# A change to a kernel

A Trainium2 kernel in Tile for eight cores. Each change is traced through the code before it is run; then its result is given, and at the end why.

## The inputs

From the reference program:

~~~python
D_MODEL = 1024
BATCH = 1
SEQ = 512
DEPTH = 2
ROPE_THETA = 10000.0
NORM_EPS = 1e-6
Q_BLOCK = 128
NEG_INF = -1e30
N_BRANCHES = 3
DIFF_HEADS = 4
DIFF_HEAD_DIM = 64
DIFF_V_DIM = 2 * DIFF_HEAD_DIM
DIFF_WIDTH = DIFF_HEADS * DIFF_V_DIM
DIL_PATTERNS = ((128, 1), (512, 4), (2048, 16))
DIL_HEADS = 4
DIL_HEAD_DIM = 64
DIL_WIDTH = DIL_HEADS * DIL_HEAD_DIM
MLA_HEADS = 8
MLA_NOPE_DIM = 64
MLA_ROPE_DIM = 32
MLA_V_DIM = 64
MLA_Q_LORA = 768
MLA_KV_LORA = 256
MLA_WIDTH = MLA_HEADS * MLA_V_DIM
MLP_HIDDEN = 4 * D_MODEL
IN_COLS = (2 * DIFF_HEADS * 2 * DIFF_HEAD_DIM + DIFF_WIDTH
           + len(DIL_PATTERNS) * 3 * DIL_HEADS * DIL_HEAD_DIM
           + MLA_Q_LORA + MLA_KV_LORA + MLA_ROPE_DIM
           + N_BRANCHES * D_MODEL)
kernel_name = "hybrid_gated_diff_dilated_mla_encoder"
_drawn_inputs = setup_float32
def setup_float32(seed: int = 0) -> dict:
    key = jax.random.key(0)
    ks = jax.random.split(key, 20)
    def nrm(k, shape, fan_in):
        return jax.random.normal(k, shape, jnp.float32) * (fan_in ** -0.5)
    def gain(k, shape):
        return 1.0 + 0.05 * jax.random.normal(k, shape, jnp.float32)
    return {
        "x": jax.random.normal(ks[0], (BATCH, SEQ, D_MODEL), jnp.float32),
        "w_in": nrm(ks[1], (DEPTH, D_MODEL, IN_COLS), D_MODEL),
        "b_gate": 0.01 * jax.random.normal(ks[2], (DEPTH, N_BRANCHES, D_MODEL), jnp.float32),
        "g_mix": gain(ks[3], (DEPTH, D_MODEL)),
        "diff_lambda": 0.1 * jax.random.normal(ks[4], (DEPTH, 4, DIFF_HEAD_DIM), jnp.float32),
        "g_diff": gain(ks[5], (DEPTH, DIFF_V_DIM)),
        "g_cq": gain(ks[6], (DEPTH, MLA_Q_LORA)),
        "g_ckv": gain(ks[7], (DEPTH, MLA_KV_LORA)),
        "w_uq": nrm(ks[8], (DEPTH, MLA_Q_LORA, MLA_HEADS * (MLA_NOPE_DIM + MLA_ROPE_DIM)), MLA_Q_LORA),
        "w_ukv": nrm(ks[9], (DEPTH, MLA_KV_LORA, MLA_HEADS * (MLA_NOPE_DIM + MLA_V_DIM)), MLA_KV_LORA),
        "w_o_diff": nrm(ks[10], (DEPTH, DIFF_WIDTH, D_MODEL), DIFF_WIDTH),
        "w_o_dil": nrm(ks[11], (DEPTH, DIL_WIDTH, D_MODEL), DIL_WIDTH),
        "w_o_mla": nrm(ks[12], (DEPTH, MLA_WIDTH, D_MODEL), MLA_WIDTH),
        "w_out": nrm(ks[13], (DEPTH, D_MODEL, D_MODEL), D_MODEL),
        "g_mlp": gain(ks[14], (DEPTH, D_MODEL)),
        "w_up": nrm(ks[15], (DEPTH, D_MODEL, MLP_HIDDEN), D_MODEL),
        "w_down": nrm(ks[16], (DEPTH, MLP_HIDDEN, D_MODEL), MLP_HIDDEN),
        "g_final": gain(ks[17], (D_MODEL,)),
    }
def setup_float32(seed=0):
    import zlib
    import numpy as np
    out = dict(_drawn_inputs(seed))
    spreads = {}
    factors = {'b_gate': 8.0, 'g_cq': 8.0, 'g_ckv': 8.0}
    for name, (base, spread) in spreads.items():
        noise = np.random.default_rng([zlib.crc32(name.encode()), seed]).standard_normal(out[name].shape)
        drawn = base * np.exp(spread * noise) if base else spread * noise
        out[name] = jnp.asarray(drawn.astype(out[name].dtype))
    for name, factor in factors.items():
        out[name] = (out[name] * factor).astype(out[name].dtype)
    return out
def setup_inputs():
    return {k: jnp.asarray(v).astype(jnp.bfloat16) for k, v in setup_float32(0).items()}
~~~

## The kernel

This version passes the check below. Parts that the changes do not touch are left out, as marked.

~~~python
import math
import ml_dtypes
import numpy as np
import concourse.bass as bass
from concourse import mybir
BF = mybir.dt.bfloat16
F32 = mybir.dt.float32
FH = mybir.dt.float16
I32 = mybir.dt.int32
ALU = mybir.AluOpType
AF = mybir.ActivationFunctionType
AX = mybir.AxisListType
# ... lines 13 to 21 left out
def _tables():
# ... lines 23 to 29 left out
    own = np.array([[4 * n + 2 * hf + c for c in range(2) for n in range(128)] for hf in range(2)])
    a = f64[None, :, None] * own[:, None, :]
    t["ropeo"] = np.stack([np.cos(a), np.sin(a)], 2).astype(np.float16)
    t["ropeq"] = (0.125 * np.stack([np.cos(a), np.sin(a)], 2)).astype(np.float16)
# ... lines 34 to 64 left out
def kernel(tc, ins, outs):
# ... lines 66 to 78 left out
    ):
        pe_half = nc.tensor.partition_id() % 2
        OWN = nc.tensor.snap(pe_half * 32)
# ... lines 82 to 211 left out
        def load_tables():
# ... lines 213 to 215 left out
            ropeq = cT["ropeq"] = cp.tile([128, 2, 256], FH, name="ropeq")
            dma(ropeq[:], tabs["ropeq"][bass.ds(half, 1)].rearrange("o p a n -> p (o a) n"))
# ... lines 218 to 220 left out
            ropeqk = cT["ropeqk"] = cp.tile([128, 2, 256], FH, name="ropeqk")
            dma(ropeqk[0:64], tabs["ropeq"][bass.ds(half, 1), 0:64].rearrange("o p a n -> p (o a) n"))
            dma(ropeqk[64:128], tabs["ropeo"][bass.ds(half, 1), 64:128].rearrange("o p a n -> p (o a) n"))
# ... lines 224 to 233 left out
        g0 = cp.tile([128, 16], F32, name="g0")
        gv = cp.tile([128, 40], F32, name="gv")
        def first_vector():
            gp = ps("rp", BF)
            nc.tensor.transpose(gp[:, 0:16], vec0[:], idb[0:16, 0:16])
            nc.vector.tensor_copy(g0[:], gp[:, 0:16])
# ... lines 240 to 246 left out
        def late_vectors():
# ... lines 248 to 259 left out
            for l in range(2):
                li = 0.8 - 0.6 * math.exp(-0.3 * l)
                nc.vector.scalar_tensor_tensor(
                    nlam[:, l:l + 1], lexp[:, l, 1:2], -li, lexp[:, l, 0:1], op0=ALU.add, op1=ALU.subtract
# ... lines 264 to 268 left out
        def rsqrt(a, shape, nm):
            y = ap.tile(shape, F32, name="rs_y", tag="rs_y" + nm)
            if shape[-1] <= 4:
                nc.gpsimd.tensor_tensor(y[:], a, mhalf[0:shape[0], 0:shape[1]], op=ALU.pow)
                return y
            t = ap.tile(shape, F32, name="rs_t", tag="rs_t" + nm)
            nc.vector.tensor_scalar(
                y[:].bitcast(I32), a.bitcast(I32), -0.5, MAGIC, op0=ALU.mult, op1=ALU.add
            )
            for _ in range(2):
                nc.vector.tensor_tensor(t[:], y[:], y[:], op=ALU.mult)
                nc.vector.scalar_tensor_tensor(t[:], t[:], -0.5, a, op0=ALU.mult, op1=ALU.mult)
                nc.vector.scalar_tensor_tensor(y[:], t[:], 1.5, y[:], op0=ALU.add, op1=ALU.mult)
            return y
# ... lines 283 to 285 left out
        def sent(cc, n, srcs):
            still.append((cc, n, srcs))
        def settle():
            for cc, n, srcs in still:
                cc.wait_inc(cc.sems[-1], n * nc.gpsimd.remote_dma_broadcast_local_sem_inc, acquire_for_writing=srcs,
                            block_collective=True)
            still.clear()
        def ag_send(cc, tiles, src, q, s0=0):
            return cc.remote_dma_broadcast_einops(
                tiles[q][:], src[:, 2 * q:2 * q + 2, :].rearrange("p b n -> p (b n)"),
                remote_sem=cc.sems[s0 + q], local_sem=cc.sems[-1], repeat="R p f -> S p R f")
        def alltoall(dst, src, stream, n=1):
            with tc.collective(replica_groups=G, shared_outs=[dst], sems=n, stream=stream) as cc:
                inc = cc.remote_dma_broadcast_einops(dst, src, remote_sem=cc.sems[0], rearrange="R p S f -> S p R f")
                cc.wait_inc(cc.sems[0], inc, acquire=[dst])
# ... lines 301 to 304 left out
            return tiles[k // 2][:, :, bass.ds(off + b, 32)].rearrange("p r (c j) -> p c r j", c=2)
        def clear(p_):
            nc.tensor.matmul(p_, onesb[:, 0:p_.shape[0]], zz[:, 0:p_.shape[1]], start=True, stop=False)
        b2 = cp.tile([128, 256], FH, name="b2")
        k2 = cp.tile([128, 256], FH, name="k2")
        k1 = cp.tile([128, 256], FH, name="k1")
        k0 = cp.tile([128, 512], FH, name="k0")
        nc.vector.memset(k0[64:128, :], 0.0)
        nc.vector.memset(b2[64:128, :], 0.0)
        nc.vector.memset(k2[64:128, :], 0.0)
        nc.vector.memset(k1[0:64, :], 0.0)
        osend = ap.tile([128, 8, 64], FH, name="osend")
        nc.vector.memset(osend[64:128], 0.0)
        ptags = ["pj", "sc", "tp"]
        ss = ap.tile([128, 4], F32, name="ss")
        junk = ap.tile([128, 1024], BF, name="junk", tag="fd")
        junk2 = ap.tile([128, 1024], BF, name="junk2", tag="fe")
        wcg = ap.tile([128, 2, 8, 128], BF, name="wcg", tag="mT")
        def turned(diags, dt, dst, scale, qs, engs):
            for q in qs:
                if diags is None:
                    p_ = ps(ptags[q % 3], dt)
                    pv = [p_[:, 0:512], p_[:, 512:1024]]
                else:
                    pv = [ps(ptags[(2 * q + j) % 3], dt)[:] for j in range(2)]
                for j in range(2):
                    b = 2 * q + j
                    for i in range(4):
                        o_ = pv[j][:, i * 128:(i + 1) * 128]
                        i_ = xall[i][:, b * 128:(b + 1) * 128]
                        if diags is None:
                            nc.tensor.transpose(o_, i_, idb[:])
                        else:
                            nc.tensor.matmul(o_, i_, diags[i][:], start=True, stop=True)
                for j in range(2):
                    b = 2 * q + j
                    o_ = hview(dst, b).rearrange("p r (c j) -> p r c j", c=4)
                    i_ = pv[j].rearrange("p (r j c) -> p r c j", r=8, c=4)
                    sc = g0[:, b:b + 1] if scale else 1.0
                    if engs[b] == "A":
                        nc.scalar.activation(o_, i_, AF.Copy, scale=sc)
                    elif scale:
                        nc.vector.tensor_scalar(o_, i_, sc, None, op0=ALU.mult)
                    else:
                        nc.vector.tensor_copy(o_, i_)
        def warm_up(n, tag="o"):
            p_ = ps(tag)
            for _ in range(n):
                nc.tensor.matmul(p_[:], onesb[:], zz[:], start=True, stop=True)
        xT = [ap.tile([128, 8, 128], BF, name="xT", tag=f"ag{q}") for q in range(4)]
        hn0 = ag_tiles("agn")
        dgs = [ap.tile([128, 128], FH, name="xdg", tag=f"xdg{i}") for i in range(4)]
        csend0 = ap.tile([128, 8, 64], F32, name="csend", tag="fa")
        crecv0 = ap.tile([128, 8, 64], F32, name="crecv", tag="fc")
        def first_stage():
            load_vecs()
# ... lines 361 to 377 stand in the diff
            for k in range(8):
                nc.vector.scalar_tensor_tensor(wcg[:, 1, k], W[0]["wc"][:, k], g0[:, k:k + 1], wcg[:, 0, k],
                                               op0=ALU.mult, op1=ALU.subtract)
# ... lines 381 to 387 stand in the diff
                turned(dgs, F32, hn0, True, range(2 * i, 2 * i + 2), "AAVVAAVV")
            alltoall(crecv0[:], csend0[:], "c0", 40)
        with tc.manual_schedule(engines={mybir.EngineType.DVE, mybir.EngineType.Pool}):
            first_stage()
        x = ap.tile([128, 8, 64], F32, name="x", tag="x", bufs=2)
        def own_tokens():
            xp = ps("tp", BF)
            for b in range(8):
                nc.tensor.transpose(xp[:, b * 64:(b + 1) * 64], xrow[:, b * 128:(b + 1) * 128], idb[0:64, 0:64])
            nc.vector.tensor_copy(x[:].rearrange("p b (c j) -> p b c j", c=4),
                                  xp[:, 0:512].rearrange("p (b j c) -> p b c j", b=8, c=4))
            pre.part(0, 8)
            late_vectors()
        R = slice(64, 96)
        def spread(cols, n, rows=False):
            d = ap.tile([64, n, 64], F32, name="spd", tag=f"spd{n}", bufs=2)
            src, dv_ = idb[0:64, 0:64], [d[:, i] for i in range(n)]
            if rows:
                src = src.rearrange("p (j c) -> p c j", c=4)
                dv_ = [v.rearrange("p (c j) -> p c j", c=4) for v in dv_]
            for i in range(n):
                nc.vector.tensor_scalar(dv_[i], src, cols[:, i:i + 1], None, op0=ALU.mult)
            def finish():
                p_ = ps("o")
                nc.tensor.matmul(p_[:, 0:64 * n], onesf[0:64, :], d[:].rearrange("p a b -> p (a b)"), start=True, stop=True)
                return p_[:, 0:64 * n].rearrange("p (a b) -> p a b", a=n)
            return finish
        class Pre:
            def __init__(self, x, gcol, lo):
                self.x, self.gcol, self.lo = x, gcol, lo
                self.hi = ap.tile([128, 8, 64], FH, name="hi", tag="hsend")
                if lo:
                    self.lw = ap.tile([128, 8, 64], FH, name="lw", tag="lo")
                else:
                    self.sq = ap.tile([128, 8, 64], BF, name="sq", tag="sq")
                    self.sp = ps("o")
                    self.rsn = ap.tile([128, 8, 64], F32, name="rsn")
            def part(self, b0, b1):
                bs = slice(b0, b1)
                g = bc(g0[:, self.gcol + b0:self.gcol + b1], 64)
# ... lines 428 to 437 stand in the diff
            def own_stats(self):
                ms = ap.tile([64, 1], F32, name="ms")
                nc.vector.tensor_scalar(ms[:], self.ssx[:] if self.lo else self.sp[0:64, 0:1], 1.0 / 1024, 1e-6,
                                        op0=ALU.mult, op1=ALU.add)
                rc = rsqrt(ms[:], [64, 1], "a")
                self.em = ap.tile([64, 1], F32, name="em")
                nc.vector.tensor_scalar(self.em[:], ms[:], 1e-6, None, op0=ALU.mult)
                self.rows = spread(rc, 1, self.lo)
            def own_rows(self):
                rp = self.rows()
                if self.lo:
                    self.rs = rp[:, 0, :]
                else:
                    rs = ap.tile([128, 64], F32, name="rs")
                    nc.vector.tensor_copy(rs[:], rp[:, 0, :])
                    self.rs = rs[:]
            def stats(self):
                self.own_rows()
                with tc.collective(replica_groups=G, shared_outs=[self.rsn[:]], sems=1, stream="r") as cc:
                    inc = cc.remote_dma_broadcast_einops(self.rsn[:], self.rs, remote_sem=cc.sems[0], repeat="R p f -> S p R f")
                    cc.wait_inc(cc.sems[0], inc, acquire=[self.rsn[:]])
            def normed(self):
                self.h = h = ap.tile([128, 8, 64], FH, name="h", tag="hn")
                for q in range(2):
                    bs = slice(4 * q, 4 * q + 4)
                    nc.gpsimd.tensor_tensor(h[:, bs], self.hi[:, bs], bcm(self.rs, 4), op=ALU.mult)
                hn = [ap.tile([128, 8, 128], FH, name="agn", tag=f"agn{q}") for q in range(4)]
                with tc.collective(replica_groups=G, shared_outs=[t[:] for t in hn], sems=5, stream="hn") as cc:
                    for q in range(4):
                        inc = ag_send(cc, hn, h, q)
                    for q in range(4):
                        cc.wait_inc(cc.sems[q], inc, acquire=[hn[q][:]])
                sent(cc, 4, [h[:]])
                return hn
            def factors(self):
                rso = ap.tile([128, 2, 8, 16], F32, name="rso")
                nc.scalar.activation(rso[:], self.rsn[:, :, bass.ds(AOWN, 32)].rearrange("p r (c j) -> p c r j", c=2), AF.Copy)
                return self.rsn[:].rearrange("p r n -> p (r n)"), rso[:].rearrange("p c r j -> p (c r j)")
        def mla_c(l, pre, ht):
            w = W[l]
            cps = ps("pj")
            for k in range(8):
                nc.tensor.matmul(cps[:], w["wc"][:, k], hview(ht, k), start=(k == 0), stop=(k == 7))
            csend = ap.tile([128, 8, 64], F32, name="csend", tag="fa")
            nc.scalar.activation(csend[:].rearrange("p b n -> p (b n)"), cps[:], AF.Copy)
            crecv = ap.tile([128, 8, 64], F32, name="crecv", tag="fc")
            alltoall(crecv[:], csend[:], "c1")
            return crecv
        def mla_k(l, pre):
            krp = ps("tp")
            wkr = W[l]["wkr"]
            nc.scalar.activation(wkr[:, :, 32:48], wkr[:, :, 16:32], AF.Copy)
            nc.scalar.activation(wkr[:, :, 48:64], wkr[:, :, 0:16], AF.Copy)
            wkr = W[l]["wkr"]
# ... lines 492 to 497 stand in the diff
            rs = pre.rs
            kt1 = ap.tile([128, 64], F32, name="kt1")
            kt2 = ap.tile([128, 64], F32, name="kt2")
            nc.vector.tensor_tensor(kt1[R], krp[R, 0:64], ropem[R, 0], op=ALU.mult)
            nc.vector.tensor_tensor(kt2[R], krp[96:128, 0:64], ropem[R, 1], op=ALU.mult)
            kr = ap.tile([128, 64], F32, name="kr")
            nc.vector.tensor_tensor(kr[R], kt1[R], kt2[R], op=ALU.add)
            krs = ap.tile([32, 2, 64], FH, name="krs")
            if pre.lo:
                nc.vector.tensor_tensor(kr[R], kr[R], rs[R], op=ALU.mult)
                nc.vector.tensor_copy(krs[:, 0], kr[R])
                krh = ap.tile([128, 64], F32, name="krh")
                nc.vector.tensor_copy(krh[R], krs[:, 0])
                nc.vector.tensor_tensor(krs[:, 1], kr[R], krh[R], op=ALU.subtract)
            else:
                nc.vector.tensor_tensor(krs[:, 0], kr[R], rs[R], op=ALU.mult)
            return krs
        def mla_sq(l, crecv):
            prec = l == 0
            c3 = crecv[:]
            csq = ap.tile([128, 8, 64], F32 if prec else BF, name="csq", tag="fd" if prec else "sq")
            nc.scalar.activation(csq[:], c3, AF.Square)
            go_after(crecv[0:1, 0, 0:1], "A", lambda: load[l]("wo"))
            wuq = W[l]["wuq"]
            nc.scalar.activation(wuq[:, :, 96:112], wuq[:, :, 80:96], AF.Copy)
            nc.scalar.activation(wuq[:, :, 112:128], wuq[:, :, 64:80], AF.Copy)
            cg = ap.tile([128, 8, 64], F32, name="cg", tag="fa")
            nc.vector.tensor_tensor(cg[:], c3, bc(gv[:, 24 + 8 * l:32 + 8 * l], 64), op=ALU.mult)
            return csq, cg
        def mla_norm(l, csq, cg, em):
            prec = l == 0
            sp = ps("o")
            on = onesf[:, 0:1] if prec else onec[:]
            if prec:
                css = ap.tile([128, 2, 64], F32, name="css")
                nc.vector.reduce_sum(css[:, 0], csq[:, 0:6].rearrange("p b n -> p n b"), axis=AX.X)
                nc.vector.reduce_sum(css[:, 1], csq[:, 6:8].rearrange("p b n -> p n b"), axis=AX.X)
                for i in range(2):
                    nc.tensor.matmul(sp[0:64, i:i + 1], css[:, i], on, start=True, stop=True)
            else:
                for b in range(8):
                    i = b // 6
                    nc.tensor.matmul(sp[0:64, i:i + 1], csq[:, b], on, start=(b in (0, 6)), stop=(b in (5, 7)))
            mc = ap.tile([64, 2], F32, name="msc")
            nc.vector.scalar_tensor_tensor(mc[:, 0:1], sp[0:64, 0:1], 1.0 / 768, em[:], op0=ALU.mult, op1=ALU.add)
            nc.vector.scalar_tensor_tensor(mc[:, 1:2], sp[0:64, 1:2], 1.0 / 256, em[:], op0=ALU.mult, op1=ALU.add)
            return spread(rsqrt(mc[:], [64, 2], "c"), 2)
        def mla_norm2(l, rows, cg):
            prec = l == 0
            rs = rows()
            ch = ap.tile([128, 8, 64], FH, name="ch", tag="ch")
            tgt = ap.tile([128, 8, 64], F32, name="cf", tag="fb") if prec else ch
            nc.vector.tensor_tensor(tgt[:, 6:8], cg[:, 6:8], bcm(rs[:, 1], 2), op=ALU.mult)
            nc.vector.tensor_tensor(tgt[:, 0:6], cg[:, 0:6], bcm(rs[:, 0], 6), op=ALU.mult)
            terms, tiles = [ch], [ag_tiles()]
            if prec:
                cl = ap.tile([128, 8, 64], FH, name="cl", tag="lo")
                nc.vector.tensor_copy(ch[:], tgt[:])
                nc.vector.tensor_tensor(cl[:], tgt[:], ch[:], op=ALU.subtract)
                terms.append(cl)
                tiles.append(ag_tiles("al"))
            return terms, tiles
        def mla_send(l, terms, tiles, krs):
            nr = 64 * len(terms)
            krr = ap.tile([32, 8, 128], FH, name="krr", tag="krr")
# ... lines 563 to 573 stand in the diff
            sent(cc, len(flat) + 1, [t[:] for t in terms] + [krs[:]])
            return krv
        def mla_qkv(l, tiles, krv):
            w = W[l]
            prec = l == 0
            wuq = w["wuq"]
            nt = 2 if prec else 1
            mq = ap.tile([128, 2, 512], FH, name="mq")
            kc = ap.tile([128, 2, 512], FH, name="kc")
            mvx = ap.tile([128, 512], FH, name="mvx")
            for i in range(nt):
                nc.gpsimd.tensor_copy(kc[R, i].rearrange("p (r n) -> p r n", r=8), krv[:, :, i * 64:(i + 1) * 64])
            go_after(krv[0:1, 0, 0:1], "P", lambda: load[l]("second"))
            kvp = ps("pj")
            for i in range(2 * nt):
                nc.tensor.matmul(kvp[:], w["wkv"][:, i % 2], hview(tiles[i // 2], 6 + i % 2), start=(i == 0), stop=(i == 2 * nt - 1))
            nc.scalar.activation(kc[0:64, 0], kvp[0:64], AF.Copy)
            nc.scalar.activation(mvx[64:128], kvp[64:128], AF.Copy)
            qp = ps("pj")
            for i in range(6 * nt):
                nc.tensor.matmul(qp[:], wuq[:, i % 6], hview(tiles[i // 6], i % 6), start=(i == 0), stop=(i == 6 * nt - 1))
            sc = 96.0 ** -0.5
            nc.scalar.activation(mq[0:64, 0], qp[0:64], AF.Copy, scale=sc)
            qt1 = ap.tile([128, 512], F32, name="qt1", tag="fc")
            qt2 = ap.tile([128, 512], F32, name="qt2", tag="fe")
            nc.vector.tensor_tensor(qt1[R], qp[R], ropemq[R, 0], op=ALU.mult)
            nc.vector.tensor_tensor(qt2[R], qp[96:128], ropemq[R, 1], op=ALU.mult)
            if prec:
                qf = ap.tile([128, 512], F32, name="qf", tag="fb")
                nc.vector.tensor_tensor(qf[R], qt1[R], qt2[R], op=ALU.add)
                nc.vector.tensor_tensor(kc[0:64, 1], kvp[0:64], kc[0:64, 0], op=ALU.subtract)
                nc.vector.scalar_tensor_tensor(mq[0:64, 1], qp[0:64], sc, mq[0:64, 0], op0=ALU.mult, op1=ALU.subtract)
                nc.gpsimd.tensor_copy(mq[R, 0], qf[R])
                nc.gpsimd.tensor_tensor(mq[R, 1], qf[R], mq[R, 0], op=ALU.subtract)
            else:
                nc.vector.tensor_tensor(mq[R, 0], qt1[R], qt2[R], op=ALU.add)
            return mq, kc, mvx
        def scaled(pp, nt, rsv):
            xs = ap.tile([128, 512], FH, name="rp_x", bufs=5)
            nc.vector.tensor_tensor(xs[:, 0:nt], pp[:, 0:nt], rsv, op=ALU.mult)
            return xs
        def plain(pp, nt):
            xs = ap.tile([128, 512], FH, name="rp_x", bufs=5)
            nc.scalar.activation(xs[:, 0:nt], pp[:, 0:nt], AF.Copy)
            return xs
        def pre_rot(xs, nt, ctab, stab, np_=128):
            t1 = ap.tile([128, 512], FH, name="rp_1", tag="rp_1", bufs=3)
            t2 = ap.tile([128, 512], FH, name="rp_2", bufs=3)
            nc.gpsimd.tensor_tensor(t1[0:np_, 0:nt], xs[0:np_, 0:nt], ctab, op=ALU.mult)
            nc.vector.tensor_tensor(t2[0:np_, 0:nt], xs[0:np_, 0:nt], stab, op=ALU.mult)
            return t1, t2
        def rot(t12, nt, outs_, np_=128, tag="rp"):
            t1, t2 = t12
            rp = ps(tag)
            nc.tensor.matmul(rp[0:np_, 0:nt], cT["idh"][0:np_, 0:np_], t1[0:np_, 0:nt], start=True, stop=False)
            nc.tensor.matmul(rp[0:np_, 0:nt], cT["perm"][0:np_, 0:np_], t2[0:np_, 0:nt], start=False, stop=True)
            for dst, rows in outs_:
                nc.scalar.activation(dst, rp[rows, 0:nt], AF.Copy)
        def layer(l, x, pre, ht):
# ... lines 633 to 637 left out
            perm, idh, ropen, ropeq, ropek0, ropeqk, mask0, mask12 = (
                cT[k][:] for k in ("perm", "idh", "ropen", "ropeq", "ropek0", "ropeqk", "mask0", "mask12"))
            wl = w["wl"]
            os4 = osend[:].rearrange("p s (a c j) -> p s a c j", a=2, c=2)
            def proj(cols, rhs_fn, n, m=128, tag="pj"):
                p_ = ps(tag)
                for k in range(8):
                    nc.tensor.matmul(p_[0:m, 0:n], cols(k), rhs_fn(k), start=(k == 0), stop=(k == 7))
                return p_
            def pair(i):
                return lambda k: wl[:, k, i:i + 2, :].rearrange("p a d -> p (a d)")
            own = lambda k: hcls(hn, k, OWN)
# ... lines 650 to 652 left out
            dk = ap.tile([128, 512], FH, name="dk")
            dq = ap.tile([128, 256], FH, name="dq")
            b1 = ap.tile([128, 256], FH, name="b1")
# ... lines 656 to 670 left out
            def softmax(sps, pb):
                nms = []
                for s_, n in sps:
                    m_ = small("nm")
                    nc.vector.reduce_max(m_[:], s_, axis=AX.X, negate=True)
                    nms.append(m_)
# ... lines 677 to 681 left out
                for s_, n in sps:
# ... lines 683 to 685 left out
                    ls.append(li)
                return ls
            def diag(ls, neg=False):
                lr = ls[0]
                if len(ls) == 2:
                    lr = small("lr")
                    nc.vector.tensor_tensor(lr[:], ls[0][:], ls[1][:], op=ALU.add)
# ... lines 693 to 720 left out
            def s_diff(qt):
                for sub in range(2):
                    rows = slice(64 * sub, 64 * sub + 64)
                    sp = ps("sc")
                    nc.tensor.matmul(sp[:], dq[rows, qt * 128:(qt + 1) * 128], dk[rows, :], start=True, stop=True)
# ... lines 726 to 735 left out
                at = ap.tile([128, 4, 128], FH, name="at", bufs=2)
                transposed([a[0], b[0]], st["Dd", qt], range(4), at[:], "A" if qt else "V")
                st["at", qt] = at
            def v_diff(qt):
                if qt == 0:
                    st["op"] = ps("o")
                    st["ss"] = small("ss", 2)
# ... lines 743 to 746 left out
                nc.scalar.activation(osq[:], op[:, qt * 128:(qt + 1) * 128], AF.Square, accum_out=st["ss"][:, qt:qt + 1])
            def n_diff():
                msd = small("msd", 2)
                nc.vector.tensor_scalar(msd[:], st["ss"][:], 1.0 / 128, 1e-6, op0=ALU.mult, op1=ALU.add)
                st["rd"] = rsqrt(msd[:], [128, 2], "d")
# ... lines 752 to 762 left out
            def s_dil(c2):
                qs = slice(c2 * 128, (c2 + 1) * 128)
                s0, s1 = ps("sc"), ps("sc")
                nc.tensor.matmul(s0[:], b1[:, qs], k0[:], start=True, stop=False)
                nc.tensor.matmul(s0[:], idb[:], mask0[:, c2], start=False, stop=True)
                nc.tensor.matmul(s1[:, 0:128], b1[:, qs], k1[:, qs], start=True, stop=False)
# ... lines 769 to 789 left out
                for kt in range(4):
                    nc.tensor.transpose(vt[:, kt * 64:(kt + 1) * 64], mvx[64:128, kt * 128:(kt + 1) * 128],
                                        idh[64:128, 64:128])
                mv = st["mv"] = ap.tile([128, 4, 64], FH, name="mv")
                nc.vector.tensor_copy(mv[:].rearrange("p a b -> p (a b)"), vt[:, 0:256])
            def s_mla(qt):
                sp = ps("pj")
                pairs = [(0, 0)] if l == 1 else [(0, 0), (1, 0), (0, 1)]
                for i, (a_, b_) in enumerate(pairs):
                    nc.tensor.matmul(sp[:], mq[0:96, a_, qt * 128:(qt + 1) * 128], kc[0:96, b_],
                                     start=(i == 0), stop=(i == len(pairs) - 1))
                pb = ap.tile([128, 512], FH, name="pb", tag="pb", bufs=4)
                st["M", qt] = (pb, softmax([(sp[:], 512)], pb))
            def t_mla(qt):
                transposed([st["M", qt][0]], st["Md", qt], range(4), mT[:, :, qt, :], "AVAV"[qt])
            def v_mla(qt):
                if qt == 0:
                    st["om"] = ps("o")
                om = st["om"]
                qs = slice(qt * 128, (qt + 1) * 128)
                for kt in range(4):
                    nc.tensor.matmul(om[0:64, qs], st["mv"][:, kt], mT[:, kt, qt, :], start=(kt == 0), stop=(kt == 3))
                if qt == 3:
                    nc.vector.tensor_copy(omsend[:, 0:4, :].rearrange("p a b -> p (a b)"), om[0:64, 0:256])
                    nc.scalar.activation(omsend[:, 4:8, :].rearrange("p a b -> p (a b)"), om[0:64, 256:512], AF.Copy)
            gs = {"n": 0}
            def fill(n):
                for _ in range(n):
                    i, k = divmod(gs["n"], 8)
                    if k == 0:
                        gs["p"] = ps("rp")
                    nc.tensor.matmul(gs["p"][:], w["wg"][:, i, k], hview(hn, k), start=(k == 0), stop=(k == 7))
                    if k == 7:
                        nc.scalar.activation(gsend[:, :, i, :], gs["p"][:].rearrange("p (s n) -> p s n", s=8), AF.Tanh,
                                             bias=hb[:, 3 * l + i:3 * l + i + 1], scale=0.5)
                    gs["n"] += 1
            if l == 0:
                other_vectors()
            crecv = crecv0 if l == 0 else mla_c(l, pre, ht)
            if l == 1:
                pre.stats()
                hn = pre.normed()
                rsn, rso = pre.factors()
            pp = proj(lambda k: w["wd"][:, 1, k], lambda k: hview(hd, k), 512)
            x_dk = plain(pp, 512) if l == 0 else scaled(pp, 512, rsn)
            pp = proj(lambda k: w["wd"][:, 0, k], lambda k: hcls(hd, k, OWN), 256, tag="sc")
            x_dq = plain(pp, 256) if l == 0 else scaled(pp, 256, rso)
            if l == 0:
                jk = ap.tile([64, 1024], BF, name="jk", tag="fd")
                pre.ssx = ap.tile([64, 1], F32, name="ssx")
                nc.scalar.activation(jk[:], xrow[:], AF.Square, accum_out=pre.ssx[:])
                pre.own_stats()
            pp = proj(lambda k: w["wd"][:, 2, k], lambda k: hview(hd, k), 512, tag="sc")
            t_dk = pre_rot(x_dk, 512, ropen[:, 0], ropen[:, 1])
            t_dq = pre_rot(x_dq, 256, ropeq[:, 0], ropeq[:, 1])
            vx = plain(pp, 512) if l == 0 else scaled(pp, 512, rsn)
            if l == 0:
# ... lines 847 to 870 stand in the diff
            pp = ps("pj")
            for i, fn in enumerate((own, oth)):
                for k in range(8):
                    nc.tensor.matmul(pp[:, i * 256:(i + 1) * 256], pair(6)(k), fn(k), start=(k == 0), stop=(k == 7))
                if i == 0:
                    rot(t_b2, 256, [(b2[0:64], slice(0, 64)), (k1[64:128], slice(64, 128))])
                    rot(t_k2, 256, [(k2[0:64], slice(0, 64))], np_=64, tag="tp")
                    s_diff(0)
            x0v = plain(pp, 512)
            t_k0 = pre_rot(x0v, 512, ropek0[:, 0], ropek0[:, 1], np_=64)
            pp = proj(lambda k: wl[:, k, 8], own, 256, m=64)
            x1v = ap.tile([64, 256], FH, name="x1v")
            nc.scalar.activation(x1v[:], pp[0:64, 0:256], AF.Copy)
            d_diff(0)
            fill(4)
            t_diff(0)
            s_diff(1)
            fill(4)
            d_diff(1)
            rot(t_k0, 512, [(k0[0:64, :], slice(0, 64))], np_=64, tag="tp")
            mq, kc, mvx = mla_qkv(l, mtiles, krv)
            vp, vp1 = ps("tp", FH), ps("tp", FH)
            for i in range(8):
                if i < 4:
                    src, rows = x0v[64:128, i * 128:(i + 1) * 128], slice(64, 128)
                elif i < 6:
                    src, rows = x2v[64:128, (i - 4) * 128:(i - 3) * 128], slice(64, 128)
                else:
                    src, rows = x1v[:, (i - 6) * 128:(i - 5) * 128], slice(0, 64)
                nc.tensor.transpose((vp1 if i >= 6 else vp)[:, i * 64:(i + 1) * 64], src, idh[rows, rows])
            for t_, a_, b_ in ((vp, 0, 6), (vp1, 6, 8)):
                nc.scalar.activation(lv[:, a_:b_].rearrange("p a d -> p (a d)"), t_[:, a_ * 64:b_ * 64], AF.Copy)
            with tc.manual_schedule(engines={mybir.EngineType.DVE}):
                v_diff(0)
                t_diff(1)
                s_dil(0)
                if l == 0:
                    fill(8)
                s_mla(0)
                s_mla(1)
                if l == 1:
                    fill(8)
                v_diff(1)
                d_dil(0)
                n_diff()
                s_dil(1)
                t_dil(0)
                d_mla(0)
                d_mla(1)
                n_diff2()
                s_mla(2)
                s_mla(3)
                vt_mla()
                fill(4)
                t_mla(0)
                t_mla(1)
                d_dil(1)
# ... lines 928 to 944 left out
            for e in range(2):
                er = slice(64 * e, 64 * e + 64)
# ... lines 947 to 952 left out
            for b in range(8):
                cb = slice(b * 128, (b + 1) * 128)
                nb_ = slice(b * 64, (b + 1) * 64)
                for hh in range(4):
                    nc.tensor.matmul(y0[:, nb_], w["woa"][:, hh, cb], orv[:, hh, :, 0, :], start=(hh == 0), stop=(hh == 3))
            for b in range(8):
                cb = slice(b * 128, (b + 1) * 128)
                nb_ = slice(b * 64, (b + 1) * 64)
# ... lines 961 to 970 left out
            nc.vector.scalar_tensor_tensor(m0[:], g4[:, :, 0, :], 1.0, v3(y0), op0=ALU.add, op1=ALU.mult)
            nc.vector.scalar_tensor_tensor(m1[:], g4[:, :, 1, :], 1.0, v3(y1), op0=ALU.add, op1=ALU.mult)
            nc.vector.tensor_tensor(m0[:], m0[:], m1[:], op=ALU.add)
# ... lines 974 to 977 left out
            for b in range(8):
                cb = slice(b * 128, (b + 1) * 128)
# ... lines 980 to 983 left out
            sq2 = ap.tile([128, 8, 64], BF, name="sq2", tag="sq")
# ... lines 985 to 987 left out
            with tc.manual_schedule(engines={mybir.EngineType.DVE}):
                for i in range(2):
                    bs = slice(4 * i, 4 * i + 4)
                    nc.vector.scalar_tensor_tensor(m2[:, bs], g4[:, bs, 2, :], 1.0, h3(y2[i]), op0=ALU.add, op1=ALU.mult)
                    nc.vector.tensor_tensor(mg[:, bs], m0[:, bs], m2[:, bs], op=ALU.add)
# ... lines 993 to 999 left out
                for i in range(2):
                    for j in range(2):
                        bs = slice(4 * i + 2 * j, 4 * i + 2 * j + 2)
                        nc.vector.scalar_tensor_tensor(x2[:, bs], h3(xo[i])[:, 2 * j:2 * j + 2], 0.5, x[:, bs],
                                                       op0=ALU.mult, op1=ALU.add)
                    for j in range(2):
                        q = 2 * i + j
                        bs = slice(2 * q, 2 * q + 2)
                        nc.vector.tensor_tensor(h2[:, bs], x2[:, bs], bc(gv[:, 8 * l + 2 * q:8 * l + 2 * q + 2], 64), op=ALU.mult)
            h2t = ag_tiles()
            with tc.collective(replica_groups=G, shared_outs=[t[:] for t in h2t], sems=5, stream="h2") as cc:
                for q in range(4):
                    inc = ag_send(cc, h2t, h2, q)
                for q in range(4):
                    cc.wait_inc(cc.sems[q], inc, acquire=[h2t[q][:]])
# ... lines 1015 to 1032 left out
            nc.vector.tensor_scalar(r2[:], sp2[:, 0:64], 1.0 / 1024, 1e-6, op0=ALU.mult, op1=ALU.add)
# ... lines 1034 to 1048 left out
            with tc.collective(replica_groups=G, shared_outs=[t[:] for t in recvs], sems=5, stream="p") as cc:
                for q in range(4):
# ... lines 1051 to 1057 left out
                    inc = cc.remote_dma_broadcast_einops(
                        recvs[q][:], sends[q][:].rearrange("p s b n -> p s (b n)"), remote_sem=cc.sems[q],
                        local_sem=cc.sems[-1], rearrange="R p S f -> S p R f")
                for q in range(4):
                    cc.wait_inc(cc.sems[q], inc, acquire=[recvs[q][:]])
            sent(cc, 4, [t[:] for t in sends])
            t3 = ap.tile([128, 8, 64], F32, name="t3", tag="fb")
            def total(q):
                bs = slice(2 * q, 2 * q + 2)
# ... lines 1067 to 1070 left out
                nc.vector.tensor_tensor(x3[:, bs], t3[:, bs], x2[:, bs], op=ALU.add)
            if l == 1:
                return x3, total
            pre = Pre(x3, 8, False)
            ht = ag_tiles()
            with tc.collective(replica_groups=G, shared_outs=[t[:] for t in ht], sems=5, stream="h") as cc:
                for q in range(4):
                    total(q)
                    pre.part(2 * q, 2 * q + 2)
                    inc = ag_send(cc, ht, pre.hi, q)
                    if q:
                        pre.sums(2 * q - 2, 2 * q)
                pre.sums(6, 8)
                for q in range(4):
                    cc.wait_inc(cc.sems[q], inc, acquire=[ht[q][:]])
            pre.own_stats()
            settle()
            sent(cc, 4, [pre.hi[:]])
            return x3, pre, ht
        pre = Pre(x, 0, True)
        x, pre, ht = layer(0, x, pre, xT)
        x, total = layer(1, x, pre, ht)
        hf = ap.tile([128, 8, 64], FH, name="hf", tag="hsend")
        sq = ap.tile([128, 8, 64], BF, name="sqx", tag="sq")
        st = ps("o")
        fp_ = [ps("pj", FH), ps("sc", FH)]
        def turn(q):
            for b in range(2 * q, 2 * q + 2):
                nc.tensor.transpose(fp_[b // 4][0:64, (b % 4) * 128:(b % 4 + 1) * 128], hf[:, b], cT["idh"][:])
                nc.tensor.matmul(st[0:64, 0:1], sq[:, b], onec[:], start=(b == 0), stop=(b == 7))
        for q in range(4):
            bs = slice(2 * q, 2 * q + 2)
# ... lines 1103 to 1106 left out
            nc.scalar.activation(sq[:, bs].rearrange("p b (j c) -> p b c j", c=4),
# ... lines 1108 to 1112 left out
        nc.vector.tensor_scalar(ms[:], st[0:64, 0:1], 1.0 / 1024, 1e-6, op0=ALU.mult, op1=ALU.add)
        rs = rsqrt(ms[:], [64, 1], "f")
# ... lines 1115 to 1120 left out
        with tc.collective(replica_groups=G, shared_outs=fr, sems=NF, stream="f") as cc:
            for i in range(NF):
                cs = slice(i * wf, (i + 1) * wf)
# ... lines 1124 to 1127 left out
                inc = cc.remote_dma_broadcast_einops(fr[i], fsend[:, cs], remote_sem=cc.sems[i], repeat="R p f -> S p R f")
            for i in range(NF):
                cc.wait_inc(cc.sems[i], inc, acquire=[fr[i]])
# ... lines 1131 to 1134 left out
~~~

## The check

Each version is built for the chip and then run in the instruction-level simulator with its race detector on. The run must end, and the outputs must be finite and agree with the reference within bounds. A version can fail by a data race, a semaphore race, a deadlock, NaN or inf, wrong values, a read of memory that it has not written, or a refusal by the build. The simulator fills memory that was never written with NaN and refuses most reads of bytes that still belong to an earlier tile. Tile gives a tile its slot at its first write; tiles of one tag take their slots in the order in which the code first writes them, while other ready work may be reordered; a deadlock over slots is found when the kernel is built.

## Change 1, to the kernel above

~~~diff
--- before.py
+++ after.py
@@ -361,17 +361,21 @@
             warm_up(8)
             first_vector()
             rst = []
+            def row_factors(i):
+                mst = ap.tile([128, 2], F32, name=f"mst{i}")
+                nc.vector.tensor_scalar(mst[:], ss[:, 2 * i:2 * i + 2], 1.0 / 1024, 1e-6, op0=ALU.mult, op1=ALU.add)
+                rst.append(rsqrt(mst[:], [128, 2], f"t{i}"))
             for i in range(4):
                 if i % 2 == 0:
                     nc.scalar.activation(junk[:], xall[i][:], AF.Square, accum_out=ss[:, i:i + 1])
                 else:
                     nc.vector.tensor_tensor_reduce(junk2[:], xall[i][:], xall[i][:], 1.0, 0.0, ALU.mult, ALU.add, ss[:, i:i + 1])
-                    mst = ap.tile([128, 2], F32, name=f"mst{i}")
-                    nc.vector.tensor_scalar(mst[:], ss[:, i - 1:i + 1], 1.0 / 1024, 1e-6, op0=ALU.mult, op1=ALU.add)
-                    rst.append(rsqrt(mst[:], [128, 2], f"t{i}"))
+                if i == 1:
+                    row_factors(0)
             turned(None, BF, xT, False, range(4), "AAVVAAVV")
-            for k in range(0, 8, 2):
+            for k in (0, 4, 2, 6):
                 nc.gpsimd.tensor_tensor(wcg[:, 0, k:k + 2], W[0]["wc"][:, k:k + 2], bc(g0[:, k:k + 2], 128), op=ALU.mult)
+            row_factors(1)
             load_vecs2()
             for i in range(4):
                 nc.vector.tensor_scalar(dgs[i][:], idh_c[:], rst[i // 2][:, i % 2:i % 2 + 1], None, op0=ALU.mult)
@@ -381,7 +385,7 @@
             warm_up(3)
             cps = ps("rp")
             for i in range(2):
-                for k in range(8):
+                for k in (0, 1, 4, 5, 2, 3, 6, 7):
                     nc.tensor.matmul(cps[:], wcg[:, i, k], hview(xT, k), start=(i == 0 and k == 0), stop=(i == 1 and k == 7))
                 if i == 1:
                     nc.vector.tensor_copy(csend0[:].rearrange("p b n -> p (b n)"), cps[:])
@@ -428,10 +432,10 @@
                 nc.vector.tensor_tensor(self.hi[:, bs], self.x[:, bs], g, op=ALU.mult)
                 if not self.lo:
                     nc.scalar.activation(self.sq[:, bs], self.x[:, bs], AF.Square)
-                else:
-                    for b in range(b0, b1):
-                        nc.vector.scalar_tensor_tensor(self.lw[:, b], self.x[:, b], g0[:, self.gcol + b:self.gcol + b + 1],
-                                                       self.hi[:, b], op0=ALU.mult, op1=ALU.subtract)
+            def low(self, b0, b1):
+                for b in range(b0, b1):
+                    nc.vector.scalar_tensor_tensor(self.lw[:, b], self.x[:, b], g0[:, self.gcol + b:self.gcol + b + 1],
+                                                   self.hi[:, b], op0=ALU.mult, op1=ALU.subtract)
             def sums(self, b0, b1):
                 for b in range(b0, b1):
                     nc.tensor.matmul(self.sp[0:64, 0:1], self.sq[:, b], onec[:], start=(b == 0), stop=(b == 7))
@@ -492,6 +496,7 @@
             terms = [pre.hi, pre.lw] if pre.lo else [pre.hi]
             n = 8 * len(terms)
             if l == 0:
+                pre.low(0, 8)
                 pre.own_rows()
             for i in range(n):
                 nc.tensor.matmul(krp[64:128, 0:64], wkr[:, i % 8], terms[i // 8][:, i % 8], start=(i == 0), stop=(i == n - 1))
@@ -563,11 +568,11 @@
             krv = krr[:].rearrange("p r f -> p (r f)")[:, 0:8 * nr].rearrange("p (r f) -> p r f", r=8)
             flat = [t for ts in tiles for t in ts]
             with tc.collective(replica_groups=G, shared_outs=[t[:] for t in flat] + [krv], sems=len(flat) + 2, stream="m") as cc:
-                cc.remote_dma_broadcast_einops(krv, krs[:].rearrange("p a n -> p (a n)")[:, 0:nr], remote_sem=cc.sems[len(flat)],
-                                               local_sem=cc.sems[-1], repeat="R p f -> S p R f")
                 for i, tt in enumerate(terms):
                     for q in (3, 0, 1, 2):
                         inc = ag_send(cc, tiles[i], tt, q, 4 * i)
+                cc.remote_dma_broadcast_einops(krv, krs[:].rearrange("p a n -> p (a n)")[:, 0:nr], remote_sem=cc.sems[len(flat)],
+                                               local_sem=cc.sems[-1], repeat="R p f -> S p R f")
                 for i, t in enumerate(flat):
                     cc.wait_inc(cc.sems[i], inc, acquire=[t[:]])
                 cc.wait_inc(cc.sems[len(flat)], inc, acquire=[krv])
@@ -847,24 +852,24 @@
                 own_tokens()
             pp = proj(pair(0), own, 256)
             x_b1 = plain(pp, 256)
-            krs = mla_k(l, pre)
             if l == 1:
                 go_after(hn[3][0:1, 0, 0:1], "A", lambda: load[1]("wg"))
+            rot(t_dk, 512, [(dk[:], slice(0, 128))])
+            t_b1 = pre_rot(x_b1, 256, ropeq[:, 0], ropeq[:, 1])
+            pp = proj(pair(2), own, 256)
+            x_b2 = plain(pp, 256)
             csq, cg = mla_sq(l, crecv)
-            rot(t_dk, 512, [(dk[:], slice(0, 128))])
             rows = mla_norm(l, csq, cg, pre.em)
+            t_b2 = pre_rot(x_b2, 256, ropeqk[:, 0], ropeqk[:, 1])
+            pp = proj(pair(4), own, 256)
+            x2v = plain(pp, 256)
             rot(t_dq, 256, [(dq[:], slice(0, 128))], tag="tp")
             vps = ps("tp", FH)
             for kt in range(4):
                 nc.tensor.transpose(vps[:, kt * 128:(kt + 1) * 128], vx[:, kt * 128:(kt + 1) * 128], idh[:])
             nc.scalar.activation(dv[:].rearrange("p a b -> p (a b)"), vps[:, 0:512], AF.Copy)
-            t_b1 = pre_rot(x_b1, 256, ropeq[:, 0], ropeq[:, 1])
-            pp = proj(pair(2), own, 256)
             terms, mtiles = mla_norm2(l, rows, cg)
-            x_b2 = plain(pp, 256)
-            t_b2 = pre_rot(x_b2, 256, ropeqk[:, 0], ropeqk[:, 1])
-            pp = proj(pair(4), own, 256)
-            x2v = plain(pp, 256)
+            krs = mla_k(l, pre)
             t_k2 = pre_rot(x2v, 256, ropek0[:, 0, 0:256], ropek0[:, 1, 0:256], np_=64)
             krv = mla_send(l, terms, mtiles, krs)
             rot(t_b1, 256, [(b1[:], slice(0, 128))], tag="tp")
~~~

### Trace

1. Hunks in order.
 - Hunk 1: row statistics move into `row_factors(i)`. Tiles become `mst0`/`mst1`, and rsqrt tags become `rs_yt0`/`rs_yt1`. The Pool loop over `wcg[:, 0]` runs k = 0, 4, 2, 6.
 - Hunk 2: the contraction order for `cps` (tag `rp`) becomes 0, 1, 4, 5, 2, 3, 6, 7.
 - Hunk 3: the writes of `self.lw` (tag `lo`) leave `Pre.part` for a new method `low`.
 - Hunk 4: `mla_k` calls `pre.low(0, 8)` when l == 0.
 - Hunk 5: the `krv` send moves after the term sends; semaphore indices are unchanged.
 - Hunk 6: `layer` is reordered. `mla_k` moves after `mla_norm2`, and projections, rotations and transposes shift. Tags `rp_x`, `rp_1`, `rp_2`, `lo`, and PSUM `pj`, `tp`, `o` are touched.

2. Hunk 1, reads of `ss`. Does `row_factors` read columns not yet written?
 - Trip i=0 writes column 0 on ScalarE and i=1 writes column 1 on VectorE. `row_factors(0)` then reads `ss[:, 0:2]`.
 - Trips i=2 and i=3 write columns 2 and 3, and `row_factors(1)` after the loop reads `ss[:, 2:4]`.
 - `rst` has entries 0 and 1 before `rst[i // 2]` reads them in the `dgs` loop. This closes.

3. Hunk 1, manual order of DVE and Pool. Can the fixed orders cross?
 - Pool runs pow for factors 0, four `wcg[:, 0]` products, then pow for factors 1.
 - DVE runs the `first_vector` copy, sums, `mst0`, the `turned` copies, `mst1`, then `dgs`.
 - The Pool products need `g0`, written early by `first_vector`, and the loaded `wc`. Pow 1 needs `mst1`, and no earlier DVE operation needs pow 1.
 - The DVE `wcg[:, 1]` operations come later and, of Pool's work, need only the products. No cycle arises.
 - The shape [128, 2] takes the `shape[-1] <= 4` pow branch, as before, with SBUF operands. The pairs 0-1, 4-5, 2-3, 6-7 cover all eight blocks.

4. Hunk 2. Does the flag order break the accumulation?
 - The first matmul issued is i=0, k=0 with start. The last is i=1, k=7 with stop. The middle ones carry neither.
 - The Trainium skill's PSUM page asks that only the first of a group clear the bits, and that holds. All k from 0 to 7 appear in both passes.

5. Hunk 5. Do the counts still match?
 - At l=0, `tiles` holds two lists of four, so `flat` has 8 and `sems` is 10.
 - Term sends use `4 * i + q`, that is 0 to 7. `krv` uses index 8 and the local semaphore is index 9.
 - `sent(cc, len(flat) + 1, ...)` expects nine local completions: eight term sends and one `krv` send. The count holds.
 - At l=1, `flat` has 4, `krv` uses index 4, and five completions are expected.

6. Hunk 6, rotating buffers. Does the earlier work starve a slot?
 - `rp_x` has five slots, first written in the order x_dk, x_dq, vx, x_b1, x_b2, x2v. The sixth needs a slot that has come free, such as x_dk's, whose readers in `pre_rot(x_dk, ...)` stand earlier.
 - `rp_1` has three slots: t_dk, t_dq, t_b1, then t_b2. The fourth needs t_dk, read by `rot(t_dk, ...)` before it. The fifth, t_k2, needs t_dq, read by `rot(t_dq, ...)` before it.
 - Both chains close.

7. Hunk 6, PSUM tag `o` at l=0.
 - The order is now `sp` in `mla_norm`, the rows tile in `mla_norm2`, then `pre.rows()` in `mla_k`.
 - `self.rs` stays in PSUM at l=0, but its printed uses are inside `mla_k`, after `own_rows`. The rows tile of `mla_norm2` has its last reads there.
 - Each tile is consumed before a later one must have its bank.

8. Hunks 3 and 4, data. Who writes `lw` before its read?
 - `pre.low(0, 8)` writes all eight blocks from `x`, `g0` and `hi`. `own_tokens` writes `x`, and its `pre.part(0, 8)` writes `hi`, both before `mla_k`.
 - The matmuls with `terms[i // 8]`, i from 8 to 15, read `lw` afterwards. The values are those of the earlier version, so this part closes.

9. Tag `lo`. Which tile is first written first?
 - `self.lw = ap.tile([128, 8, 64], FH, name="lw", tag="lo")` is requested in `Pre.__init__`, but that call takes no slot.
 - `cl = ap.tile([128, 8, 64], FH, name="cl", tag="lo")` is requested in `mla_norm2` when `prec`.
 - Earlier order: `own_tokens` wrote `lw` in `part`, `mla_k` read it for the last time, and then `mla_norm2` wrote `cl`. The slot passed from lw to cl.
 - New order: `own_tokens` writes `hi` but no longer `lw`. `terms, mtiles = mla_norm2(l, rows, cg)` writes `cl` through the subtract. Then `krs = mla_k(l, pre)` writes `lw` in `low`.
 - So `cl` takes the slot first, and `lw` must wait for its release. Neither tile gives `bufs`.
 - The pool line is among those left out. Other tiles of `ap` name `bufs=2`, `3`, `4` or `5` where several are wanted, including `x` with `bufs=2`, which supports one slot by default.

10. When is `cl` released?
 - `mla_send` comes after `mla_k` and sends `cl` in its second trip, i=1. Then `sent(cc, len(flat) + 1, [t[:] for t in terms] + [krs[:]])` records it.
 - `settle` waits for all nine local completions with `acquire_for_writing=srcs`. `cl` is among `srcs`, so its release follows that wait.
 - One of the nine is the `krv` send, which reads `krs`. At l=0 `krs` comes from `kr`, which comes from `krp`, whose second eight matmuls read `lw`.
 - The cycle is: `lw` waits for `cl`'s slot; `cl` waits for the ninth completion; the `krv` send waits for `krs`; `krs` waits for `lw`.

11. Does hunk 5 break the cycle by sending the terms first?
 - The eight term sends can now precede the `krv` send, but the release still hangs on the wait for nine.
 - Can the scheduler write `lw` before `cl`? Tiles of one tag are first written in code order, so it cannot.
 - Any `settle` call in omitted lines would still need this collective's `krv` completion, because `sent` records a single count of nine. The cycle stands.

12. Layer 1 for completeness. `pre.lo` is False there, `low` is not called, and `tgt` is `ch`, so tag `lo` is untouched. `mla_k` reads `hi` and the SBUF `rs` written in `own_rows`, called by `stats`. No second fault shows.

13. Weighing. The statistics, contraction order, send counts and rotating buffers hold. The slot cycle on tag `lo` at layer 0 is met on every schedule, given one slot for the tag, and a deadlock over slots is found when the kernel is built. The remaining doubt is the omitted pool default: two slots would let both tiles live. The forecast is a deadlock at build time.

Verdict before the run: it deadlocks (chance of passing: 6 in 100).

### Result

The version deadlocked.

~~~text
concourse.bass_interp.DeadlockException: Deadlock detected!
Tile precv_1408 (needed by I-1413, InstRemoteDMABroadcastHostgenTriggerAnt from kernel.py::1054) is waiting for a slot of tag 'agn0' of pool 'act' (bufs=1); all of that tag's slots are held by agn_217.
Tile precv_1409 (needed by I-1413, InstRemoteDMABroadcastHostgenTriggerAnt from kernel.py::1054) is waiting for a slot of tag 'agn1' of pool 'act' (bufs=1); all of that tag's slots are held by agn_218.
Tile precv_1410 (needed by I-1413, InstRemoteDMABroadcastHostgenTriggerAnt from kernel.py::1054) is waiting for a slot of tag 'agn2' of pool 'act' (bufs=1); all of that tag's slots are held by agn_219.
Tile precv_1411 (needed by I-1413, InstRemoteDMABroadcastHostgenTriggerAnt from kernel.py::1054) is waiting for a slot of tag 'agn3' of pool 'act' (bufs=1); all of that tag's slots are held by agn_220.
Tile ag_1304 (needed by I-1309, InstRemoteDMABroadcastHostgenTriggerAnt from kernel.py::1015) is waiting for a slot of tag 'ag0' of pool 'act' (bufs=1); all of that tag's slots are held by ag_591.
Tile ag_1305 (needed by I-1309, InstRemoteDMABroadcastHostgenTriggerAnt from kernel.py::1015) is waiting for a slot of tag 'ag1' of pool 'act' (bufs=1); all of that tag's slots are held by ag_592.
Tile ag_1306 (needed by I-1309, InstRemoteDMABroadcastHostgenTriggerAnt from kernel.py::1015) is waiting for a slot of tag 'ag2' of pool 'act' (bufs=1); all of that tag's slots are held by ag_593.
Tile ag_1307 (needed by I-1309, InstRemoteDMABroadcastHostgenTriggerAnt from kernel.py::1015) is waiting for a slot of tag 'ag3' of pool 'act' (bufs=1); all of that tag's slots are held by ag_594.
Tile lw_400 (needed by I-605, InstTensorScalarPtr from kernel.py::437) is waiting for a slot of tag 'lo' of pool 'act' (bufs=1); all of that tag's slots are held by cl_595.
If the tiles on a line above must be live at the same time, raise bufs= for their tag or give some of them another tag.
[cut]
~~~

## Trying a fix

Steps 9 to 11 found it: `lw_400`, needed by I-605, waits for tag `lo` with bufs=1, held by `cl_595`. The other waiting lines are likely consequences; the message is cut. `lw` needs a slot independent of `cl`; tag `sq` fits and looks idle then.

~~~diff
--- before.py
+++ after.py
@@ -422,5 +422,5 @@
                 self.hi = ap.tile([128, 8, 64], FH, name="hi", tag="hsend")
                 if lo:
-                    self.lw = ap.tile([128, 8, 64], FH, name="lw", tag="lo")
+                    self.lw = ap.tile([128, 8, 64], FH, name="lw", tag="sq")
                 else:
                     self.sq = ap.tile([128, 8, 64], BF, name="sq", tag="sq")
~~~

At layer 0 the printed `csq` uses `fd`, and `sq2` is first written long after the `krp` matmuls finish with `lw`. Both are 1024 bytes per partition, so no space is added. `lw` no longer waits for the nine completions and the cycle opens. A left-out earlier use of `sq`, or a second slot cycle or race behind the first, remains possible but is unlikely. Chance of passing: 85 in 100.

The patched version passed the check.

The run confirms that with `lw` off tag `lo` the build, simulator and race detector pass; it was not run on a chip. The patch cures the fault and keeps every hunk of the change. Its cost is that later writers of `sq`, such as `sq2`, now wait for `lw`. That `sq` is idle earlier rested partly on left-out lines. Calling `mla_k` before `mla_norm2` would likely serve too, at the cost of part of the reordering. No run tested a hunk alone.

## Why change 1 failed

The rule comes from the check's description: a tile gets its slot at its first write, and tiles of one tag are first written in code order. Before the change `lw` was written in `part` and last read in `mla_k`, before `mla_norm2` wrote `cl`, so the slot passed on without a cycle. The return path through the counted sends is read from the code, not printed by the message.

On a chip. The build stops while the instructions are being ordered, so no program exists and nothing reaches a chip.

The trace in hindsight. Step 9 decided it, by finding `cl` ahead of `lw` on one tag; step 10 closed the cycle through the count of nine and `krs`.

Step 3 lists the DVE order loosely as "sums, `mst0`": `row_factors(0)` runs at i == 1, so the column 3 sum comes after `mst0`. Its conclusion stands, since `mst0` reads columns 0 and 1 only.

Step 9 inferred one slot from other tiles' `bufs=`, with the pool line left out; the message settles that, and with it step 13's doubt. The patched version passed, so no second fault was hidden behind the first for this check.

To carry over. When a tile's first write is moved past another tile of the same tag, redo the tag's first-write order against its number of slots. Then check whether the new holder's release, including a counted send completion, depends on the tile now waiting.
